# A change to a kernel

A Trainium2 kernel in raw Bass for eight cores. Each change is traced through the code before it is run; then its result is given, and at the end why.

## The inputs

From the reference program:

~~~python
D_MODEL = 1024
BATCH = 32
SEQ = 2048
DEPTH = 1
HEAD_DIM = 64
N_HEADS = D_MODEL // HEAD_DIM
NSA_HEADS = N_HEADS // 2
SB_HEADS = N_HEADS - NSA_HEADS
NSA_KV_GROUPS = 2
NSA_REP = NSA_HEADS // NSA_KV_GROUPS
CMP_BLOCK = 32
CMP_STRIDE = 16
CMP_HIDDEN = 256
SEL_BLOCK = 64
SEL_TOP = 8
SEL_QBLK = 32
WINDOW = 512
QBLK = 128
N_BUCKETS = 32
MAX_DISTANCE = 128
D_FF = 2816
CONV_WIDTH = 3
EPS = 1e-6
NEG_INF = -1e30
FORCED_BONUS = 1e6
NSA_WIDTH = NSA_HEADS * HEAD_DIM
SB_WIDTH = SB_HEADS * HEAD_DIM
KV_WIDTH = NSA_KV_GROUPS * HEAD_DIM
GATE_WIDTH = NSA_HEADS * 3
IN_SPLIT_SIZES = (NSA_WIDTH, KV_WIDTH, KV_WIDTH, KV_WIDTH, KV_WIDTH, KV_WIDTH, KV_WIDTH,
                  GATE_WIDTH, SB_WIDTH, SB_WIDTH, SB_WIDTH)
IN_COLS = sum(IN_SPLIT_SIZES)
def setup_inputs(seed: int = 0) -> dict:
    key = jax.random.key(seed)
    ks = jax.random.split(key, 24)
    f32 = jnp.float32
    L = DEPTH
    def normal(k, shape, scale):
        return jax.random.normal(k, shape, f32) * scale
    def gain(k, shape):
        return 1.0 + 0.02 * jax.random.normal(k, shape, f32)
    return {
        'x': normal(ks[0], (BATCH, SEQ, D_MODEL), 1.0),
        'norm1_w': gain(ks[1], (L, D_MODEL)),
        'w_in': normal(ks[2], (L, D_MODEL, IN_COLS), D_MODEL ** -0.5),
        'cmp_pos_k': normal(ks[3], (L, CMP_BLOCK, HEAD_DIM), 0.1),
        'cmp_pos_v': normal(ks[4], (L, CMP_BLOCK, HEAD_DIM), 0.1),
        'cmp_k_w1': normal(ks[5], (L, CMP_BLOCK * HEAD_DIM, CMP_HIDDEN), (CMP_BLOCK * HEAD_DIM) ** -0.5),
        'cmp_k_w2': normal(ks[6], (L, CMP_HIDDEN, HEAD_DIM), CMP_HIDDEN ** -0.5),
        'cmp_v_w1': normal(ks[7], (L, CMP_BLOCK * HEAD_DIM, CMP_HIDDEN), (CMP_BLOCK * HEAD_DIM) ** -0.5),
        'cmp_v_w2': normal(ks[8], (L, CMP_HIDDEN, HEAD_DIM), CMP_HIDDEN ** -0.5),
        'gate_b': normal(ks[9], (L, GATE_WIDTH), 0.01),
        'nsa_out_norm_w': gain(ks[10], (L, NSA_WIDTH)),
        'sb_out_norm_w': gain(ks[11], (L, SB_WIDTH)),
        'w_out': normal(ks[12], (L, D_MODEL, D_MODEL), D_MODEL ** -0.5),
        'norm2_w': gain(ks[13], (L, D_MODEL)),
        'w_up': normal(ks[14], (L, D_MODEL, 2 * D_FF), D_MODEL ** -0.5),
        'conv_w': normal(ks[15], (L, CONV_WIDTH, 2 * D_FF), CONV_WIDTH ** -0.5),
        'conv_b': normal(ks[16], (L, 2 * D_FF), 0.01),
        'w_down': normal(ks[17], (L, D_FF, D_MODEL), D_FF ** -0.5),
        'rel_bias': normal(ks[18], (N_BUCKETS, NSA_HEADS), 0.1),
        'final_norm_w': gain(ks[19], (D_MODEL,)),
    }
~~~

## The kernel

This version passes the check below. Parts that the changes do not touch are left out, as marked.

~~~python
import numpy as np
from contextlib import ExitStack
import concourse.bass as bass
import concourse.mybir as mybir
from concourse.bass_utils import run_bass_kernel_spmd
F32 = mybir.dt.float32
BF16 = mybir.dt.bfloat16
AF = mybir.ActivationFunctionType
ALU = mybir.AluOpType
AX = mybir.AxisListType
T = 2048
D = 1024
# ... lines 13 to 16 left out
ENGS = ['pe', 'act', 'dve', 'pool', 'sp']
# ... lines 18 to 21 left out
        self.eng, self.prio, self.grp, self.cost, self.r, self.w, self.ops = eng, prio, grp, cost, r, w, ops
        self.nbytes = 0
# ... lines 24 to 50 left out
def list_schedule(tasks):
# ... lines 52 to 76 left out
    busy = {e: 0.0 for e in ENGS}
# ... lines 78 to 85 left out
    while events:
        now = events[0][0]
        while events and events[0][0] <= now + 1e-9:
# ... lines 89 to 91 left out
            elif kind == 1:
# ... lines 93 to 100 left out
                else:
                    _hpush(avail[t.eng], (t.prio, i))
        for ei, e in enumerate(ENGS):
            if idle[e] and avail[e]:
                _, i = _hpop(avail[e])
                t = tasks[i]
                order.append(i)
                log.append((now, now + t.cost, e, t.prio, i))
                end = now + t.cost
                idle[e] = False
# ... lines 111 to 118 stand in the diff
                    npred[j] -= 1
                    lat = 0.0 if (tasks[j].eng == e and e == 'pe') else 0.1
                    f = end if lat == 0.0 else fin + lat
                    ready_t[j] = max(ready_t[j], f)
                    if npred[j] == 0:
                        _hpush(events, (max(now, ready_t[j]), 1, j))
    assert len(order) == n, (len(order), n)
    list_schedule.last = (now, busy)
# ... lines 127 to 129 left out
class Sched:
# ... lines 131 to 138 left out
        self.rec = None
        self.prio = 0.0
# ... lines 141 to 151 left out
        for (src, v) in deps:
# ... lines 153 to 158 left out
        for src, v in best.items():
# ... lines 160 to 170 left out
    def brk(self):
        self.grp += 1
# ... lines 173 to 180 left out
    def op(self, eng, fn, r=(), w=(), cost=0.3):
# ... lines 182 to 196 left out
    def dma(self, eng, out, in_, slot, r=(), w=(), nbytes=262144):
        if self.rec is not None:
            t = Task(eng, self.prio, self.grp, 0.55 if eng == 'pool' else 0.06, set(r), set(w), [(out, in_, slot, r, w)])
            t.nbytes = nbytes
            self.rec.append(t)
            self.brk()
            return
        waits = self._waits(eng, self._collect(r, w))
        n = self.dcnt.get(slot, 0) + 1
        self.dcnt[slot] = n
        src = ('dma', slot)
        self.prog[eng].append((waits, (lambda e, o=out, i=in_: e.dma_start(out=o, in_=i)), (src, n)))
        self._record((src, n), r, w)
    def flush(self):
        tasks, self.rec = self.rec, None
        order = list_schedule(tasks)
        for i in order:
# ... lines 214 to 216 left out
            elif t.nbytes:
                out, in_, slot, r, w = t.ops[0]
# ... lines 219 to 222 left out
    def barrier(self):
        latest = []
        for e in ENGS:
            if self.cnt[e] > 0:
                latest.append((e, self.cnt[e] - 1))
        for slot, n in self.dcnt.items():
            latest.append((('dma', slot), n))
        for e in ENGS:
            waits = self._waits(e, latest)
            if waits:
                self.prog[e].append((waits, None, None))
        self.lastw.clear()
        self.readers.clear()
    def emit(self, nc, st):
# ... lines 237 to 245 left out
        def wait_of(src, v):
            if isinstance(src, tuple):
                return getsem(src), 16 * v
            k = rank[src][v]
            return getsem((src, k // CH)), k % CH + 1
        plan = {}
        for e in ENGS:
            lst = []
            for waits, fn, opid in self.prog[e]:
                ws = [wait_of(s, v) for (s, v) in waits]
                inc = None
                if fn is not None:
                    src, v = opid
                    if isinstance(src, tuple):
                        inc = (getsem(src), 16)
                    elif v in rank[src]:
                        k = rank[src][v]
                        inc = (getsem((src, k // CH)), 1)
# ... lines 264 to 289 left out
class Arena:
# ... lines 291 to 293 left out
        self.off = 0
        self.peak = 0
    def mark(self):
        return self.off
    def release(self, m):
        self.off = m
    def alloc(self, shape, dtype, parts=128):
# ... lines 301 to 371 left out
def _prep_weights(inp):
# ... lines 373 to 405 left out
    cp = np.stack([cw[0], cw[1], cw[2], cb], axis=1).reshape(44, 128, 4).transpose(1, 0, 2)
# ... lines 407 to 409 left out
def build_program(nseq):
    nc = bass.Bass("TRN2", target_bir_lowering=False)
    S = Sched()
# ... lines 413 to 422 left out
    b31_d = din('b31', (1, 8))
    cblk_d = din('c_blk', (32, 2048))
    ccm_d = din('c_cmask', (128, 256))
# ... lines 426 to 428 left out
    wdn_d = din('w_down_r', (22, 128, 1024))
    wout_d = din('w_out_r', (8, 128, 1024))
    w1_d = din('w1r', (128, 32, 256))
    w2k_d = din('w2k_r', (128, 2, 128))
    w2v_d = din('w2v_r', (128, 2, 64))
    posT_d = din('posT', (128, 32))
    n1_d = din('norm1_w', (1, 1024))
# ... lines 436 to 438 left out
    gb_d = din('gate_b', (1, 24))
    cp_d = din('convp', (128, 44, 4))
    cid_d = din('c_ident', (128, 128))
    ctri_d = din('c_tri', (128, 128))
    ctrx_d = din('c_trix', (128, 128))
    cone_d = din('c_ones2', (128, 128))
    onT_d = din('onormT', (128, 8))
    cstr_d = din('c_strict', (128, 128))
    cwc_d = din('c_wincorr', (128, 128))
    covl_d = din('c_ovl', (128, 32))
# ... lines 449 to 453 left out
    A = Arena(arena_t, NEL)
    PSA = st.enter_context(nc.psum_tensor("ps", [128, 8, 512], F32))
    PS = [PSA[:, i, :] for i in range(8)]
    def psf(b):
        return PS[b]
    def psb(b):
        return PS[b].bitcast(BF16)
    def nel(ap):
        k = 1
        for q_ in ap.shape[1:]:
# ... lines 464 to 470 stand in the diff
    def act(out, in_, func, r, w, bias=None, scale=None, accum=None, eng='act'):
        kw = {}
        if bias is not None:
            kw['bias'] = bias
        if scale is not None:
            kw['scale'] = scale
        if accum is not None:
            kw['accum_out'] = accum
        S.op('act', lambda e, o=out, i=in_, f=func, k=kw: e.activation(out=o, in_=i, func=f, **k), r=r, w=w, cost=0.18 + 0.00084 * nel(out) + (0.2 if accum is not None else 0.0))
    def vcost(eng, out, *ins):
        per = 0.0021 if eng == 'pool' else (0.00053 if all(q_.dtype == BF16 for q_ in (out,) + ins) else 0.00106)
        return 0.16 + per * nel(out)
    def tt(eng, out, in0, in1, op, r, w):
        S.op(eng, lambda e, o=out, a=in0, b=in1, p=op: e.tensor_tensor(out=o, in0=a, in1=b, op=p), r=r, w=w, cost=vcost(eng, out, in0, in1))
# ... lines 485 to 489 left out
    def stt(eng, out, in0, scalar, in1, op0, op1, r, w):
        S.op(eng, lambda e, o=out, a=in0, s=scalar, b=in1, p0=op0, p1=op1: e.scalar_tensor_tensor(out=o, in0=a, scalar=s, in1=b, op0=p0, op1=p1), r=r, w=w, cost=vcost(eng, out, in0))
    def cp(eng, out, in_, r, w):
        if eng == 'act':
            S.op('act', lambda e, o=out, i=in_: e.copy(out=o, in_=i), r=r, w=w, cost=0.18 + 0.00084 * nel(out))
        else:
            S.op(eng, lambda e, o=out, i=in_: e.tensor_copy(out=o, in_=i), r=r, w=w, cost=vcost(eng, out, in_))
# ... lines 497 to 507 left out
    def run_sched(items):
        ev = {}
        for k, stages in enumerate(items):
            for (lag, prio, fn) in stages:
                ev.setdefault(k + lag, []).append((prio, k, len(ev), fn))
# ... lines 513 to 515 left out
    def memset(eng, ap, val, w):
        S.op(eng, lambda e, a=ap, v=val: e.memset(a, v), r=(), w=w, cost=0.1 + 0.0005 * nel(ap))
    def recip(v, key):
        S.op('dve', lambda e, v=v: e.reciprocal(out=v, in_=v), r=[key], w=[key], cost=0.17 + 0.0011 * nel(v))
    def reduce_add(out, in_, r, w):
        S.op('dve', lambda e, o=out, i=in_: e.tensor_reduce(out=o, in_=i, axis=AX.X, op=ALU.add), r=r, w=w, cost=0.16 + 0.00106 * nel(in_))
    ident = A.alloc([128], BF16)
    tri = A.alloc([128], BF16)
    trix = A.alloc([128], BF16)
    ones2 = A.alloc([128], F32)
# ... lines 526 to 532 stand in the diff
    corr = A.alloc([8, 256], BF16)
    vcA = A.alloc([2, 97], BF16)
    b31c = A.alloc([8], F32)
    gateb = A.alloc([24], F32)
    convp = A.alloc([44, 4], F32)
    normw1 = A.alloc([1024], F32)
    onormw = A.alloc([512], F32)
    w2k = A.alloc([2, 128], BF16)
    w2v = A.alloc([2, 64], BF16)
    cbrow = A.alloc([256], F32)
# ... lines 543 to 596 stand in the diff
            mlp_plan.append(wup_d[j].rearrange("p a b -> p (a b)"))
            mlp_plan.append(wup_d[22 + j].rearrange("p a b -> p (a b)"))
    wstate = {'issued': 0, 'next': 0, 'mlp': 0}
    def w_load(src):
        k = wstate['issued']
        S.dma('pool', ws[k % NWS], src, slot='ws%d' % (k % NWS), w=[('ws', k % NWS)], nbytes=262144)
        wstate['issued'] = k + 1
    def w_issue():
        k = wstate['mlp']
        if k < len(mlp_plan):
            wstate['mlp'] = k + 1
            w_load(mlp_plan[k])
    def w_get():
        k = wstate['next']
        wstate['next'] = k + 1
        assert k < wstate['issued']
        return ws[k % NWS].rearrange("p (a b) -> p a b", a=8), ('ws', k % NWS)
    lo64, hi64 = slice(0, 64), slice(64, 128)
    groups = {}
    def buf(group, shape, dtype, keys):
        o0 = A.off
# ... lines 618 to 624 stand in the diff
            for (p0, p1, pk) in live:
                if p0 < o1 and o0 < p1:
                    old.extend(k for k in pk if k not in keys)
                    if p0 < o0:
                        keep.append((p0, o0, pk))
                    if o1 < p1:
                        keep.append((o1, p1, pk))
                else:
                    keep.append((p0, p1, pk))
            S.fence(old, keys)
            live[:] = keep + [(o0, o1, keys)]
    R4 = range(4)
    r1 = A.mark()
# ... lines 638 to 643 left out
    kcvcT = buf('att1', [16, 33, 2], BF16, ['kcvc', 'kch'])
# ... lines 645 to 665 left out
    w1sb = buf('w1', [32, 256], BF16, ['w1sb'])
# ... lines 667 to 676 left out
    assert A.off <= r3
    A.release(r3)
# ... lines 679 to 681 left out
    r3w = A.mark()
    Eb = [buf('s', [2, 512], BF16, [('E', k)]) for k in range(3)]
    SPb = [buf('s', [2, 512], BF16, [('SP', k)]) for k in range(3)]
    Xb = [buf('s', [2, 512], BF16, [('X', k)]) for k in range(3)]
    osb = [buf('s', [512], F32, [('osb', k)]) for k in range(2)]
    rsd = buf('s', [512], F32, ['rsd'])
    r_end = A.mark()
# ... lines 689 to 695 stand in the diff
    hb = [buf('out', [1024], F32, [('hb', k)]) for k in range(3)]
    hxb = [buf('out', [1024], F32, [('hx', k)]) for k in range(2)]
    hub = [buf('out', [1024], BF16, [('hu', k)]) for k in range(2)]
    normw2 = buf('out', [1024], F32, ['normw2'])
    assert A.off <= r3, (A.off, r3)
    A.release(r1)
    actL = buf('mlp', [16, 1024], BF16, [('act', j) for j in range(16)])
    assert A.off <= r2
    A.release(r2c)
    actH = buf('mlp', [6, 1024], BF16, [('act', j) for j in range(16, 22)])
    dxb = [buf('mlp', [1024], F32, [('dx', k)]) for k in range(2)]
    dob = [buf('mlp', [1024], F32, [('do', k)]) for k in range(2)]
    normwf = buf('mlp', [1024], F32, ['normwf'])
    assert A.off <= r3, (A.off, r3)
# ... lines 710 to 718 stand in the diff
    ub0 = [buf('x0', [1024], BF16, [('ub0', k)]) for k in range(2)]
# ... lines 720 to 725 stand in the diff
        return ring[pos['f'] % len(ring)]
    def evac(eng, dst, src, scale, rk, wk):
        if eng == 'act':
            act(dst, src, AF.Copy, rk, wk, scale=scale)
        else:
            ts('dve', dst, src, scale, None, ALU.mult, None, rk, wk)
    def chain(bk, n, l_fn, r_fn, rk):
        for dc in range(8):
            if dc == 4:
                S.brk()
                S.prio += 1.0
            mm(psf(bk)[:, 0:n], l_fn(dc), r_fn(dc), dc == 0, dc == 7, rk, [('ps', bk)])
        S.brk()
    def proj_F(Q, ch, ring, engs, parts):
        def go():
            w_load(win_d[ch].rearrange("p a b -> p (a b)"))
            wch, wk = w_get()
            bk = fbank(ring)
            chain(bk, 512, lambda dc: wch[:, dc, :], lambda dc: uT[:, dc, :], [wk, 'uT'])
            eng = engs[pos['f'] % len(engs)]
            for (dst, src, scale, keyw) in parts:
                evac(eng, dst, src(psf(bk)), scale, [('ps', bk)], [keyw])
        return go
    def norm1_units(b, Q, ring):
        units = []
        for il in range(4):
            def mk(il=il):
                i = 4 * Q + il
                xb, kx = xb4[il % 2], ('xb4', il % 2)
                ub, ku = ub3[il % 2], ('ub', il % 2)
                if Q == 0:
                    xb, kx = xb0[il % 3], ('xb0', il % 3)
                    ub, ku = ub0[il % 2], ('ub0', il % 2)
                kr = ('rstd', i)
                rc = rstd[:, i:i + 1]
                def go():
                    S.dma('sp', xb, x_d[b, 128 * i:128 * i + 128, :], slot='y%d' % (il % 3 if Q == 0 else 4 + il % 2), w=[kx], nbytes=524288)
                    if Q <= 1:
                        act(ub, xb, AF.Square, [kx], [ku, kr], accum=rc)
                    else:
                        tt('dve', xsq, xb, xb, ALU.mult, [kx], ['xsq'])
                        reduce_add(rc, xsq, ['xsq'], [kr])
                    rsq(rc, 1.0 / D, kr)
                    stt('dve', ub, xb, rc, normw1, ALU.mult, ALU.mult, [kx, kr, 'normw1'], [ku])
                    bk = fbank(ring)
                    S.brk()
                    for dc in range(8):
                        tp(psb(bk)[:, dc * 128:(dc + 1) * 128], ub[:, dc * 128:(dc + 1) * 128], ident, [ku, 'ident'], [('ps', bk)])
                    S.brk()
                    cp('dve', uT[:, :, 128 * il:128 * il + 128], psb(bk).rearrange("p (a b) -> p a b", a=8), [('ps', bk)], ['uT'])
# ... lines 776 to 778 left out
    def projn_units(Q, ring, engs):
# ... lines 780 to 786 left out
        for il in range(4):
            def mk(il=il):
                i = 4 * Q + il
                def go():
                    bk = fbank(ring)
                    chain(bk, 280, lambda dc: uT[:, dc, 128 * il:128 * il + 128], lambda dc: wta[:, dc, :], ['wta', 'uT'])
                    cp('dve', vAll[:, i, :, :, 0:64], psf(bk)[:, 0:256].rearrange("p (v g d) -> p v g d", v=2, g=2), [('ps', bk)], [('va', Q)])
                    tt('dve', gT[:, i, :], psf(bk)[:, 256:280], gateb, ALU.add, [('ps', bk), 'gateb'], [('gT', Q)])
                    if il == 3:
                        gv = gT[:, 4 * Q:4 * Q + 4, :]
                        act(gv, gv, AF.Exp, [('gT', Q)], [('gT', Q)], scale=-1.0)
                        ts('dve', gv, gv, 1.0, None, ALU.add, None, [('gT', Q)], [('gT', Q)])
                        recip(gv, ('gT', Q))
                return go
# ... lines 801 to 808 stand in the diff
                if i % 8 == 0:
                    S.brk()
# ... lines 811 to 817 stand in the diff
            tt('dve', gx, psf(bk)[:, 0:256], cbrow, ALU.add, [('ps', bk), 'cbrow'], ['gx'])
            tt('dve', gt_, gx, gx, ALU.mult, ['gx'], ['gt'])
            ts('dve', gt_, gt_, 0.044715, 1.0, ALU.mult, ALU.add, ['gt'], ['gt'])
            tt('dve', gt_, gt_, gx, ALU.mult, ['gt', 'gx'], ['gt'])
            act(gt_, gt_, AF.Exp, ['gt'], ['gt'], scale=-1.5957691216057308)
            ts('dve', gt_, gt_, 1.0, None, ALU.add, None, ['gt'], ['gt'])
            recip(gt_, 'gt')
            tt('dve', gel, gx, gt_, ALU.mult, ['gx', 'gt'], ['gel'])
        def c2():
            bk = fbank(ring)
            for hcc in range(2):
                tp(psb(bk)[:, 128 * hcc:128 * hcc + 128], gel[:, 128 * hcc:128 * hcc + 128], ident, ['gel', 'ident'], [('ps', bk)])
            S.brk()
            cp('dve', geluT.rearrange("p a b -> p (a b)"), psb(bk)[:, 0:256], [('ps', bk)], ['geluT'])
        def c3():
            bk = fbank(ring)
# ... lines 834 to 839 left out
        def c4():
            bk = fbank(ring)
# ... lines 842 to 849 left out
    def projs_units(Q, ring, engs):
# ... lines 851 to 853 left out
        for il in range(4):
            def mk(il=il):
                i = 4 * Q + il
                def go():
                    bk = fbank(ring)
                    chain(bk, 512, lambda dc: uT[:, dc, 128 * il:128 * il + 128], lambda dc: wtb[:, dc, :], ['wtb', 'uT'])
                    cp(engs[pos['f'] % len(engs)], vS[:, i, :], psf(bk), [('ps', bk)], [('vs', Q)])
# ... lines 861 to 870 left out
    def zslot():
        pos['z'] += 1
        return 2 * (pos['z'] % 2)
# ... lines 874 to 895 left out
    def topk(g, Q, ring):
# ... lines 897 to 903 left out
        bk = fbank(ring)
# ... lines 905 to 909 left out
    def headnorm(g, Q, ring):
# ... lines 911 to 917 left out
        bk = fbank(ring)
# ... lines 919 to 926 left out
        S.prio = p0 + lag
    def cmp_item(Q, g, rp, k_, ring):
        def go(p0):
            zb = zslot()
# ... lines 931 to 952 left out
    def att_item(Q, g, rp, branch, segs, first, last, k_, ring):
        def go(p0):
            zb = zslot()
# ... lines 956 to 961 left out
            for e in range(2):
# ... lines 963 to 969 left out
                for (c, t0, t1) in segs:
                    a0, a1 = max(t0, c - 4 * Q), min(t1, c + 1 - 4 * Q)
                    if a0 <= a1:
                        o0 = a0 + 4 * Q - c
# ... lines 974 to 1001 left out
    def nsa_items(Q, ring):
        items = []
        for branch, gs in ((2, (0,)), (0, (0,)), (2, (1,)), (0, (1,)), (1, (0, 1))):
            for g in gs:
                for rp in range(2):
                    if branch == 0:
                        items.append(cmp_item(Q, g, rp, len(items), ring))
                        continue
                    sl = win_segs(Q) if branch == 2 else [[(c, max(0, c - 4 * Q), 3)] for c in range(4 * Q + 4)]
                    for n_, segs in enumerate(sl):
                        items.append(att_item(Q, g, rp, branch, segs, n_ == 0, n_ == len(sl) - 1, len(items), ring))
        return items
# ... lines 1014 to 1020 stand in the diff
            first = (c == 4 * Q + 3)
            zk = [('ps', zb), ('ps', zb + 1)]
            ck = [('ps', 4), ('ps', 5)]
            hs = [lo64, hi64]
            at(p0, 0)
            for e in range(2):
                mm(psf(zb + e)[:, lo:512], ksbT[hs[e], hp, 128 * c:128 * c + 128], qsT[hs[e], hp, lo:512], True, not diag, [('kb', c // 4, hp), ('qs', hp)], [zk[e]], half=True)
            if diag:
                for e in range(2):
                    mm(psf(zb + e)[:, lo:lo + 128], ident, strict, False, True, ['ident', 'strict'], [zk[e]])
            act(E[:, :, lo:512], PSA[:, zb:zb + 2, lo:512], AF.Exp, zk, [kE])
            act(SP[:, :, lo:512], E[:, :, lo:512], AF.Ln, [kE], [kS], bias=1.0)
            at(p0, 1)
# ... lines 1034 to 1056 left out
    def sb_items(Q, ring):
        items = []
# ... lines 1059 to 1081 left out
    def out_units(b, i, ring, busy):
        h_, kh = hb[i % 3], ('hb', i % 3)
        xb, kx = hxb[i % 2], ('hx', i % 2)
        ub, ku = hub[i % 2], ('hu', i % 2)
        rc, kr = rstd[:, i:i + 1], ('rstd', i)
        def u_h(half):
            def go():
                if half == 0:
                    S.dma('sp', xb, x_d[b, 128 * i:128 * i + 128, :], slot='hx%d' % (i % 2), w=[kx], nbytes=524288)
                bk = fbank(ring)
                for c in range(8):
                    if c == 4:
                        S.brk()
                        S.prio += 1.0
                    mm(psf(bk), mixT[:, c, 128 * i:128 * i + 128], wout[:, c, 512 * half:512 * half + 512], c == 0, c == 7, [('mix', i // 4), 'wout'], [('ps', bk)])
                S.brk()
                sl = slice(512 * half, 512 * half + 512)
                tt('dve', h_[:, sl], psf(bk), xb[:, sl], ALU.add, [('ps', bk), kx], [kh])
            return go
        def u_n():
            S.dma('sp', out_d[b, 128 * i:128 * i + 128, :], h_, slot='hst%d' % (i % 3), r=[kh], w=[('outh', i)], nbytes=524288)
            if busy:
                tt('pool', xb, h_, h_, ALU.mult, [kh], [kx])
                reduce_add(rc, xb, [kx], [kr])
            else:
                act(ub, h_, AF.Square, [kh], [ku, kr], accum=rc)
            rsq(rc, 1.0 / D, kr)
            stt('dve', ub, h_, rc, normw2, ALU.mult, ALU.mult, [kh, kr, 'normw2'], [ku])
        def u_t():
            bk = fbank(ring)
            S.brk()
# ... lines 1113 to 1119 stand in the diff
        seq = []
        for k in range(len(us) + 1):
            if k < len(us):
                seq += us[k][:3]
            if k > 0:
                seq.append(us[k - 1][3])
        return seq
    def actT(j):
        return actL[:, j, :] if j < 16 else actH[:, j - 16, :]
# ... lines 1129 to 1164 stand in the diff
        for tl in range(8):
            i = 8 * blk + tl
            for half in range(2):
                def go(p0, tl=tl, i=i, half=half):
                    xb, kx = dxb[i % 2], ('dx', i % 2)
                    ob, ko = dob[i % 2], ('do', i % 2)
                    kf = ('fx', i)
                    if half == 0:
                        S.dma('sp', xb, out_d[b, 128 * i:128 * i + 128, :], slot='dx%d' % (i % 2), r=[('outh', i)], w=[kx], nbytes=524288)
                    pb = 4 + (2 * tl + half) % 4
                    at(p0, 0)
                    for j in range(22):
                        if j in (8, 16, 20):
                            S.brk()
                        mm(psf(pb), actT(j)[:, 128 * tl:128 * tl + 128], wdn[:, j, 512 * half:512 * half + 512], j == 0, j == 21, [('act', j), ('wdn', j)], [('ps', pb)])
                    S.brk()
                    sl = slice(512 * half, 512 * half + 512)
                    tt('dve', xb[:, sl], psf(pb), xb[:, sl], ALU.add, [('ps', pb), kx], [kx])
                    if half == 1:
                        act(ob, xb, AF.Square, [kx], [ko, kf], accum=fx[:, i:i + 1])
                        rsq(fx[:, i:i + 1], 1.0 / D, kf)
                        stt('dve', ob, xb, fx[:, i:i + 1], normwf, ALU.mult, ALU.mult, [kx, kf, 'normwf'], [ko])
                        S.dma('sp', out_d[b, 128 * i:128 * i + 128, :], ob, slot='ost%d' % (i % 2), r=[ko], w=[('outf', i), ('outh', i)], nbytes=524288)
                items.append(go)
        return items
    def prelude(b, ring):
        def p0():
            claim('att1')
            claim('x0')
            S.dma('pool', wta.rearrange("p a b -> p (a b)"), wta_d.rearrange("p a b -> p (a b)"), slot='wta', w=['wta'], nbytes=573440)
            for g in range(2):
                S.dma('pool', ksA[64:96, g, :], cblk_d, slot='blk%d' % g, w=['ksM'])
            memset('dve', kwA[64:96].rearrange("p a b c -> p (a b c)").bitcast(F32), 0.0, [('kw', 0), ('kw', 1)])
# ... lines 1198 to 1217 stand in the diff
            u_()
        claim('sbq')
# ... lines 1220 to 1226 stand in the diff
                claim('w1')
                claim('x')
            claim('s')
            units = projqk_units(Q, range(nh, 4), RS, ['dve'])
            if Q < 3:
                cu = comp_units(Q + 1, RS)
                def c_1(cu=cu):
                    claim('c')
                    cu[1]()
                units += [cu[0]] + norm1_units(b, Q + 1, RS) + projn_units(Q + 1, RS, ['act', 'dve'] if Q == 0 else ['dve']) + [c_1] + cu[2:]
            else:
                def o_0():
                    claim('u2')
# ... lines 1240 to 1246 stand in the diff
        wstate['mlp'] = 0
        for _ in range(NWS):
            w_issue()
        for u_ in out_seq(b, range(12, 16), [4, 5, 6, 7], False):
            pos['p'] += 1.0
            S.brk()
            S.prio = pos['p']
            u_()
        claim('mlp')
        S.dma('sp', normwf, nf_d[0:1, :].partition_broadcast(128), slot='nwf', w=['normwf'], nbytes=524288)
        for blk in range(2):
            weave(up_items(b, blk), [], [])
            last = blk == 1 and b + 1 < nseq
            weave(down_items(b, blk), [(prelude(b + 1, RP), 0.0, 1.0)] if last else [], [])
    S.flush()
    model = (round(list_schedule.last[0], 1), {e: round(v, 1) for e, v in list_schedule.last[1].items()})
    S.barrier()
# ... lines 1264 to 1284 left out
~~~

## The check

Each version is built for the chip and then run in the instruction-level simulator with its race detector on. The run must end, and the outputs must be finite and agree with the reference within bounds. A version can fail by a data race, a semaphore race, a deadlock, NaN or inf, wrong values, a read of memory that it has not written, or a refusal by the build. The simulator fills memory that was never written with NaN and refuses most reads of bytes that still belong to an earlier tile.

## Change 1, to the kernel above

~~~diff
--- before.py
+++ after.py
@@ -111,8 +111,9 @@
                 busy[e] += t.cost
                 _hpush(events, (end, 0, ei))
                 if t.nbytes:
-                    dma_free[0] = max(dma_free[0], end) + t.nbytes / 2.0e5
-                    fin = dma_free[0] + 2.0
+                    d0 = max(dma_free[0], end)
+                    dma_free[0] = d0 + t.nbytes / 2.4e5
+                    fin = d0 + 2.0 + t.nbytes / 1.2e5
                 else:
                     fin = end + (0.12 if e == 'pe' else 0.0)
                 for j in succ[i]:
@@ -464,7 +465,7 @@
             k *= q_
         return k
     def mm(out, lhsT, rhs, start, stop, r, w, skip=False, half=False):
-        c_ = max(0.07, 0.00045 * nel(out)) * (0.5 if half else 1.0)
+        c_ = max(0.07, 0.00043 * nel(out)) * (0.5 if half else 1.0)
         S.op('pe', lambda e, o=out, l=lhsT, rr=rhs, s0=start, s1=stop, sk=skip: e.matmul(o, lhsT=l, rhs=rr, start=s0, stop=s1, skip_group_check=sk), r=r, w=w, cost=c_)
     def tp(out, in_, idn, r, w):
         S.op('pe', lambda e, o=out, i=in_, d=idn: e.transpose(o, i, d), r=r, w=w, cost=0.12)
@@ -526,7 +527,6 @@
     onormT = A.alloc([8], F32)
     strict = A.alloc([128], BF16)
     wincorr = A.alloc([128], BF16)
-    onescol = A.alloc([2], BF16)
     band = A.alloc([224], BF16)
     patc = A.alloc([8, 512], BF16)
     addc = A.alloc([16, 32], F32)
@@ -543,54 +543,54 @@
     ws = [A.alloc([1024], BF16) for _ in range(NWS)]
     rstd = A.alloc([16], F32)
     m_common = A.mark()
+    S.rec = []
+    S.prio = 1.0
     def ld(eng, dst, src, slot, wkey):
-        S.dma(eng, dst, src, slot=slot, w=[wkey])
+        S.dma(eng, dst, src, slot=slot, w=wkey if isinstance(wkey, list) else [wkey], nbytes=512 * nel(dst))
+    vck = [('vc', Q) for Q in range(4)]
+    S.prio = -2.0
     ld('pool', ident, cid_d, 'c0', 'ident')
-    ld('pool', tri, ctri_d, 'c1', 'tri')
-    ld('pool', trix, ctrx_d, 'c20', 'trix')
-    ld('sp', ones2, cone_d, 'c21', 'ones2')
-    ld('sp', onormT, onT_d, 'c22', 'onormT')
-    ld('pool', strict, cstr_d, 'c2', 'strict')
+    ld('sp', normw1, n1_d[0:1, :].partition_broadcast(128), 'c10', 'normw1')
+    S.prio = 1.0
+    memset('dve', vcA[:, :, 64:65], 1.0, vck)
+    memset('dve', vcA[0:1, :, 64:65], 0.0, vck)
+    ld('sp', gateb, gb_d[0:1, :].partition_broadcast(128), 'c8', 'gateb')
+    ld('sp', b31c, b31_d[0:1, :].partition_broadcast(128), 'c17', 'b31c')
     ld('pool', wincorr, cwc_d, 'c3', 'wincorr')
     ld('pool', band[0:42], cbd_d, 'c4', 'band')
     ld('sp', addc.rearrange("p a b -> p (a b)"), cadd_d, 'c5', 'addc')
-    ld('pool', vcA[:, 0, 65:97], covl_d, 'c6', 'vcA')
-    ld('pool', vcA[:, 1, 65:97], covl_d, 'c7', 'vcA')
-    ld('sp', gateb, gb_d[0:1, :].partition_broadcast(128), 'c8', 'gateb')
-    ld('sp', convp.rearrange("p a b -> p (a b)"), cp_d.rearrange("p a b -> p (a b)"), 'c9', 'convp')
-    ld('sp', normw1, n1_d[0:1, :].partition_broadcast(128), 'c10', 'normw1')
+    ld('pool', vcA[:, 0, 65:97], covl_d, 'c6', vck)
+    ld('pool', vcA[:, 1, 65:97], covl_d, 'c7', vck)
     ld('sp', onormw, on_d[0:1, 0:512].partition_broadcast(128), 'c13', 'onormw')
     ld('pool', w2k.rearrange("p a b -> p (a b)"), w2k_d.rearrange("p a b -> p (a b)"), 'c14', 'w2k')
     ld('pool', w2v.rearrange("p a b -> p (a b)"), w2v_d.rearrange("p a b -> p (a b)"), 'c15', 'w2v')
-    memset('dve', onescol, 1.0, ['onescol'])
-    memset('dve', vcA[:, :, 64:65], 1.0, ['vcA'])
-    memset('dve', vcA[0:1, :, 64:65], 0.0, ['vcA'])
     m0 = A.mark()
     corg = A.alloc([8, 256], F32)
     patg = A.alloc([8, 512], F32)
     cmk = A.alloc([256], F32)
     pmk = A.alloc([512], F32)
-    w1sb = A.alloc([32, 256], BF16)
-    ld('sp', b31c, b31_d[0:1, :].partition_broadcast(128), 'c17', 'b31c')
+    posT = A.alloc([32], BF16)
+    posB = A.alloc([32, 64], BF16)
+    m0e = A.mark()
+    A.release(m0)
+    ld('pool', posT, posT_d, 'c16', 'posT')
     ld('sp', corg.rearrange("p a b -> p (a b)"), cor_d.rearrange("p a b -> p (a b)"), 'c18', 'corg')
+    ld('sp', cmk, ccm_d, 'c23', 'cmk')
     ld('sp', patg[0:42].rearrange("p a b -> p (a b)"), pat_d.rearrange("p a b -> p (a b)"), 'c19', 'patg')
-    ld('sp', cmk, ccm_d, 'c23', 'cmk')
     ld('sp', pmk[0:42], cpm_d, 'c24', 'pmk')
-    S.dma('pool', w1sb.rearrange("p a b -> p (a b)"), w1_d.rearrange("p a b -> p (a b)"), slot='w1', w=['w1sb'])
     for h in range(8):
         stt('dve', corr[:, h, :], corg[:, h, :], b31c[:, h:h + 1], cmk, ALU.subtract, ALU.add, ['corg', 'b31c', 'cmk'], ['corr'])
+    for h in range(8):
         stt('dve', patc[0:42, h, :], patg[0:42, h, :], b31c[0:42, h:h + 1], pmk[0:42], ALU.subtract, ALU.add, ['patg', 'b31c', 'pmk'], ['patc'])
-    posT = A.alloc([32], BF16)
-    posB = A.alloc([32, 64], BF16)
-    ld('pool', posT, posT_d, 'c16', 'posT')
     cp('dve', posB, posT.unsqueeze(2).to_broadcast([128, 32, 64]), ['posT'], ['posB'])
-    for i in range(32):
-        for kv in range(2):
-            rows = slice(64 * kv, 64 * kv + 64)
-            mm(psf(0)[rows, 0:256], posB[rows, i, :], w1sb[rows, i, :], i == 0, i == 31, ['w1sb', 'posB'], [('ps', 0)], skip=True)
-    cp('dve', cbrow, psf(0)[:, 0:256], [('ps', 0)], ['cbrow'])
-    S.barrier()
-    A.release(m0)
+    S.prio = 2.0
+    ld('pool', tri, ctri_d, 'c1', 'tri')
+    ld('pool', trix, ctrx_d, 'c20', 'trix')
+    ld('pool', strict, cstr_d, 'c2', 'strict')
+    ld('sp', ones2, cone_d, 'c21', 'ones2')
+    ld('sp', onormT, onT_d, 'c22', 'onormT')
+    ld('sp', convp.rearrange("p a b -> p (a b)"), cp_d.rearrange("p a b -> p (a b)"), 'c9', 'convp')
+    S.prio = -1.0
     mlp_plan = []
     for blk in range(2):
         for j in range(22):
@@ -618,7 +618,7 @@
         ap = A.alloc(shape, dtype)
         groups.setdefault(group, []).append((o0, A.off, list(keys)))
         return ap
-    live = []
+    live = [(m0, m0e, ['corg', 'patg', 'cmk', 'pmk', 'posT', 'posB'])]
     def claim(group):
         for (o0, o1, keys) in groups[group]:
             old, keep = [], []
@@ -689,7 +689,7 @@
     A.release(r3w)
     wtb = buf('wtb', [8, 512], BF16, ['wtb'])
     A.release(r2)
-    u2T = buf('u2', [8, 2052], BF16, [('u2', i) for i in range(-1, 16)])
+    u2T = buf('u2', [8, 2048], BF16, [('u2', i) for i in range(16)])
     assert A.off <= r2b
     A.release(r2b)
     wout = buf('out', [8, 1024], BF16, ['wout'])
@@ -710,9 +710,11 @@
     A.release(r3)
     wdn = buf('mlp', [22, 1024], BF16, [('wdn', j) for j in range(22)])
     r3t = A.mark()
-    accg = [buf('mlp', [344], F32, [('acc', 0, k)]) for k in range(2)]
-    accv_ = [buf('mlp', [344], F32, [('acc', 1, k)]) for k in range(2)]
-    sil = [buf('mlp', [344], F32, [('sil', k)]) for k in range(2)]
+    accg = [buf('mlp', [1024], F32, [('acc', 0, k)]) for k in range(2)]
+    accv_ = [buf('mlp', [1024], F32, [('acc', 1, k)]) for k in range(2)]
+    assert A.off <= r_end
+    A.release(r3t)
+    w1s0 = buf('w10', [32, 256], BF16, ['w1s0'])
     assert A.off <= r_end
     A.release(r3t)
     xb0 = [buf('x0', [1024], F32, [('xb0', k)]) for k in range(3)]
@@ -720,6 +722,7 @@
     assert A.off <= r_end, (A.off, r_end)
     A.release(r_end)
     fx = A.alloc([16], F32)
+    halo = A.alloc([44, 2], F32)
     pos = {'p': 0.0, 'z': 0, 'f': 0, 'e': 0}
     def fbank(ring):
         pos['f'] += 1
@@ -801,8 +804,9 @@
             units.append(mk())
         return units
     def comp_units(Q, ring):
+        w1_, w1k = (w1s0, 'w1s0') if Q == 0 else (w1sb, 'w1sb')
         def c0():
-            S.dma('pool', w1sb.rearrange("p a b -> p (a b)"), w1_d.rearrange("p a b -> p (a b)"), slot='w1', w=['w1sb'], nbytes=2097152)
+            S.dma('pool', w1_.rearrange("p a b -> p (a b)"), w1_d.rearrange("p a b -> p (a b)"), slot=w1k, w=[w1k], nbytes=2097152)
         def c1():
             bk = fbank(ring)
             for i in range(32):
@@ -811,7 +815,7 @@
                     S.prio += 0.5
                 for kv in range(2):
                     rows = slice(64 * kv, 64 * kv + 64)
-                    mm(psf(bk)[rows, 0:256], kcvcT[rows, i % 16, i // 16:i // 16 + 32, :].rearrange("p n g -> p (n g)"), w1sb[rows, i, :], i == 0, i == 31, ['w1sb', 'kcvc', 'kch'], [('ps', bk)], skip=True, half=True)
+                    mm(psf(bk)[rows, 0:256], kcvcT[rows, i % 16, i // 16:i // 16 + 32, :].rearrange("p n g -> p (n g)"), w1_[rows, i, :], i == 0, i == 31, [w1k, 'kcvc', 'kch'], [('ps', bk)], skip=True, half=True)
             S.brk()
             if Q < 3:
                 cp('dve', kcvcT[:, :, 0, :], kcvcT[:, :, 32, :], ['kcvc'], ['kch'])
@@ -1014,7 +1018,7 @@
     def sb_item(Q, hp, c, k_, ring):
         def go(p0):
             lo = 128 * (max(c, 4 * Q) - 4 * Q)
-            zb = zslot()
+            zb = 0
             E, SP, X = Eb[k_ % 3], SPb[k_ % 3], Xb[k_ % 3]
             kE, kS, kX = ('E', k_ % 3), ('SP', k_ % 3), ('X', k_ % 3)
             diag = c >= 4 * Q
@@ -1113,7 +1117,7 @@
             for dc in range(8):
                 tp(psb(bk)[:, dc * 128:(dc + 1) * 128], ub[:, dc * 128:(dc + 1) * 128], ident, [ku, 'ident'], [('ps', bk)])
             S.brk()
-            cp('dve' if busy or i % 2 else 'act', u2T[:, :, 2 + 128 * i:2 + 128 * i + 128], psb(bk).rearrange("p (a b) -> p a b", a=8), [('ps', bk)], [('u2', i)])
+            cp('dve' if busy or i % 2 else 'act', u2T[:, :, 128 * i:128 * i + 128], psb(bk).rearrange("p (a b) -> p a b", a=8), [('ps', bk)], [('u2', i)])
         return [u_h(0), u_h(1), u_n, u_t]
     def out_seq(b, tiles, ring, busy):
         us = [out_units(b, i, ring, busy) for i in tiles]
@@ -1129,36 +1133,33 @@
     def up_items(b, blk):
         items = []
         for j in range(22):
-            o0 = 0
-            for t_, nt in enumerate((342, 341, 341)):
-                def go(p0, j=j, o0=o0, nt=nt, t_=t_):
-                    if t_ == 0:
-                        wcur[0] = w_get()
-                        wcur[1] = w_get()
-                    n_ = pos['e'] % 2
-                    pos['e'] += 1
-                    col0 = 1024 * blk + o0
-                    ku = [('u2', i) for i in range(max(-1, (col0 - 2) // 128), min(15, (col0 + nt - 1) // 128) + 1)]
-                    for which, pb, accs, fc in ((0, 0 + n_, accg, j), (1, 2 + n_, accv_, 22 + j)):
-                        wch, wk = wcur[which]
-                        G = psf(pb)
+            def go(p0, j=j):
+                n_ = j % 2
+                for which, accs, fc in ((0, accg, j), (1, accv_, 22 + j)):
+                    wch, wk = w_get()
+                    pb = 4 * n_ + 2 * which
+                    gk = [('ps', pb), ('ps', pb + 1)]
+                    for half in range(2):
                         at(p0, 0)
+                        c0 = 1024 * blk + 512 * half
                         for dc in range(8):
-                            mm(G[:, 0:nt + 2], wch[:, dc, :], u2T[:, dc, col0:col0 + nt + 2], dc == 0, dc == 7, [wk] + ku, [('ps', pb)])
-                        ac = accs[n_][:, 0:nt]
-                        ak = ('acc', which, n_)
-                        act(ac, G[:, 2:nt + 2], AF.Identity, [('ps', pb), 'convp'], [ak], bias=convp[:, fc, 3:4], scale=convp[:, fc, 2:3])
-                        stt('dve', ac, G[:, 1:nt + 1], convp[:, fc, 1:2], ac, ALU.mult, ALU.add, [('ps', pb), 'convp', ak], [ak])
-                        stt('dve', ac, G[:, 0:nt], convp[:, fc, 0:1], ac, ALU.mult, ALU.add, [('ps', pb), 'convp', ak], [ak])
-                    act(sil[n_][:, 0:nt], accg[n_][:, 0:nt], AF.Silu, [('acc', 0, n_)], [('sil', n_)])
-                    tt('pool', actT(j)[:, o0:o0 + nt], sil[n_][:, 0:nt], accv_[n_][:, 0:nt], ALU.mult, [('sil', n_), ('acc', 1, n_)], [('act', j)])
-                    if t_ == 2:
-                        w_issue()
-                        w_issue()
-                        if blk == 0:
-                            S.dma('pool', wdn[:, j, :], wdn_d[j], slot='wdn%d' % (j % 4), w=[('wdn', j)], nbytes=262144)
-                items.append(go)
-                o0 += nt
+                            mm(psf(pb + half), wch[:, dc, :], u2T[:, dc, c0:c0 + 512], dc == 0, dc == 7, [wk] + [('u2', i) for i in range(c0 // 128, c0 // 128 + 4)], [gk[half]])
+                    G = PSA[:, pb:pb + 2, :].rearrange("p a b -> p (a b)")
+                    ac, ak = accs[n_], ('acc', which, n_)
+                    act(ac, G, AF.Identity, gk + ['convp'], [ak], bias=convp[:, fc, 3:4], scale=convp[:, fc, 2:3])
+                    stt('dve', ac[:, 1:1024], G[:, 0:1023], convp[:, fc, 1:2], ac[:, 1:1024], ALU.mult, ALU.add, gk + ['convp', ak], [ak])
+                    stt('dve', ac[:, 2:1024], G[:, 0:1022], convp[:, fc, 0:1], ac[:, 2:1024], ALU.mult, ALU.add, gk + ['convp', ak], [ak])
+                    if blk == 0:
+                        cp('dve', halo[:, fc, :], G[:, 1022:1024], gk + [ak], [('halo', fc)])
+                    else:
+                        stt('dve', ac[:, 0:2], halo[:, fc, :], convp[:, fc, 0:1], ac[:, 0:2], ALU.mult, ALU.add, [('halo', fc), 'convp', ak], [ak])
+                        stt('dve', ac[:, 0:1], halo[:, fc, 1:2], convp[:, fc, 1:2], ac[:, 0:1], ALU.mult, ALU.add, [('halo', fc), 'convp', ak], [ak])
+                    w_issue()
+                act(accg[n_], accg[n_], AF.Silu, [('acc', 0, n_)], [('acc', 0, n_)])
+                tt('pool', actT(j), accg[n_], accv_[n_], ALU.mult, [('acc', 0, n_), ('acc', 1, n_)], [('act', j)])
+                if blk == 0:
+                    S.dma('pool', wdn[:, j, :], wdn_d[j], slot='wdn%d' % (j % 4), r=[('act', max(0, j - 2))], w=[('wdn', j)], nbytes=262144)
+            items.append(go)
         return items
     def down_items(b, blk):
         items = []
@@ -1198,20 +1199,27 @@
             memset('dve', qa[64:96].rearrange("p a b -> p (a b)").bitcast(F32), 0.0, [('qm', 0), ('qm', 1)])
             memset('dve', vAll[:, :, :, :, 64:65], 1.0, [('va', Q) for Q in range(4)])
             memset('dve', kcvcT[:, :, 0:1, :], 0.0, ['kch'])
-        return [p0] + norm1_units(b, 0, ring) + projn_units(0, ring, ['act', 'dve'])
-    wcur = [None, None]
+        def p1():
+            claim('w10')
+            comp_units(0, ring)[0]()
+        def p2():
+            bk = fbank(ring)
+            for i in range(32):
+                for kv in range(2):
+                    rows = slice(64 * kv, 64 * kv + 64)
+                    mm(psf(bk)[rows, 0:256], posB[rows, i, :], w1s0[rows, i, :], i == 0, i == 31, ['w1s0', 'posB'], [('ps', bk)], skip=True, half=True)
+            S.brk()
+            cp('dve', cbrow, psf(bk)[:, 0:256], [('ps', bk)], ['cbrow'])
+        return [p0] + norm1_units(b, 0, ring) + [p1] + projn_units(0, ring, ['act', 'dve']) + ([p2] if b == 0 else [])
     RP = [0, 1, 2, 3]
-    S.rec = []
     for u_ in prelude(0, RP):
         S.brk()
         u_()
-    F1 = (3.0, 1.2, 0.8, 0.95)
+    F1 = (1.4, 0.8, 0.7, 0.95)
     for b in range(nseq):
         S.prio = pos['p'] + 0.5
         claim('mix')
-        claim('w1')
         cu = comp_units(0, [4, 5, 6, 7])
-        cu[0]()
         claim('c')
         for u_ in cu[1:]:
             S.brk()
@@ -1220,7 +1228,7 @@
         for Q in range(4):
             claim('n')
             claim('wtb')
-            RN, RS = [6, 7], [7]
+            RN, RS = [6, 7], [2, 3, 7]
             nh = (4, 1, 1, 1)[Q]
             weave(nsa_items(Q, RN), [(projs_units(Q, RN, ['dve', 'act']) + projqk_units(Q, range(nh), RN, ['dve', 'act']), 0.0, 0.85)], RN)
             if Q < 3:
@@ -1240,7 +1248,6 @@
                     claim('out')
                     S.dma('pool', wout, wout_d.rearrange("c p n -> p c n"), slot='wout', w=['wout'], nbytes=2097152)
                     S.dma('sp', normw2, n2_d[0:1, :].partition_broadcast(128), slot='nw2', w=['normw2'], nbytes=524288)
-                    memset('dve', u2T[:, :, 0:2], 0.0, [('u2', -1)])
                 units += [o_0]
                 units += out_seq(b, range(12), RS, True)
             weave(sb_items(Q, RS), [(units, 0.0, F1[Q])], RS)
~~~

### Trace

1. Hunks in order.
 - The DMA time model in `list_schedule` and the `mm` cost change.
 - `onescol` goes.
 - Setup loads move into the recording with priorities, and `vcA` is keyed `('vc', Q)`. The cbrow matmuls and `S.barrier()` leave setup.
 - `live` is seeded with m0..m0e.
 - u2T shrinks to 2048 columns.
 - `accg`/`accv_` grow to 1024 and `sil` goes. `w1s0` (group `w10`) and `halo` are new.
 - `comp_units` picks `w1s0` at Q 0.
 - `sb_item` is fixed to banks 0 and 1, with RS = [2, 3, 7].
 - `up_items` uses 2-bank outputs and a saved halo.
 - The prelude gains `p1` and `p2`.
 - The loop loses `claim('w1')`, and the u2 pad memset goes.

2. Scheduler. Do new costs change which edges exist? `fin` and `c_` set only times; a task enters when `npred[j] == 0`, and the per-engine order is read from that order. Any cost gives an order in which every predecessor comes first, so no cycle of waits can come from it.

3. The barrier. Its waits covered every constant. Now each reader must name the key. Printed readers do: `[ku, 'ident']`, `'normw1'`, `'gateb'`, `['ident', 'strict']`, `'convp'`, `'cbrow'`. The readers of `patc`, `corr`, `band`, `addc`, `w2k` and `vcA` stand in left-out lines, so their keys cannot be checked. The four `vck` names match a per-Q key scheme. Among the writers, memset, memset, DMA c6 and DMA c7 all write the same keys and are chained.

4. Setup scratch. Bytes: corg 8192, patg 16384, cmk 1024, pmk 2048, posT 64, posB 64·32·2 = 4096. The sum is 31808, with posB at m0+27712. `A.release(m0)` makes r1 equal m0. `p2` reads posB after `claim('att1')` in `p0`; does an att1 buffer overwrite it? The allocation right after r1 is left out. `A.release(r1)` followed by `actL` (16·1024·2 = 32768 bytes) with `assert A.off <= r2` shows r1..r2 holds at least 32768. mixT is 8 × 2048 bf16 = 32768, stays live until the out units beside u2T at r2, and is dead once `actL` is claimed. That fits mixT lying at r1 in group `mix`. `claim('mix')` comes after the prelude, and the seeded `live` entry makes it fence on `posB`, so the p2 reads come first.

5. `p2` and `w1s0`. `p1` claims `w10` after all four norm1 units, which used xb0/ub0 in the same bytes: 3·4096 + 2·2048 = 16384, and w1s0 is 32·256·2 = 16384. The claim fences the x0 keys. The DMA writes `w1s0`; p2 reads `['w1s0', 'posB']`, and cbrow is written under its own key before c1 reads it. For b = 1, p2 is skipped, cbrow persists in common space, and w1s0 is loaded again over the acc buffers, fenced through `live`.

6. Is the dropped `claim('w1')` at Q 0 missed? c1 of Q 0 uses `w1_ = w1s0`, and `claim('w1')` still precedes Q+1's `cu[0]`. Later claims over w1s0 bytes fence on its key, and c1 is recorded before `claim('n')`. `claim('c')` comes before c1, but gx depends on c1's PSUM result, after all w1s0 reads.

7. p2's PSUM. Rows 0-63 and 64-127 of one bank each open with start. The Trainium skill states that the clear covers bank × quadrants written, so the two halves do not clear each other. The form of the matmul is that of c1.

8. `up_items`, j = 0: n_ = 0, which 0 uses banks 0,1 and which 1 uses 2,3. j = 1 uses 4,5 and 6,7; j = 21 uses 4..7. Each half writes 512 fp32, one bank. ACT reads `G` across two banks of 1024 fp32; the skill says one instruction may read several PSUM banks. Could ACT and DVE read one bank at once? Each `stt` lists `ak`, written by the `act`, so it waits for it. `cp` of halo lists `gk + [ak]` and also follows. Later PE writes wait on readers of both keys. Each `stt` on `G` has a single PSUM input; GpSimd touches only SBUF.

9. Conv values. Tap 2 plus bias cover 0..1023. Tap 1 adds G[0..1022] to ac[1..1023], tap 0 adds G[0..1021] to ac[2..1023]. In block 1, ac[0] += w0·halo[0] + w1·halo[1], and ac[1] += w0·halo[1]. Halo holds columns 1022 and 1023, so this is the causal result. In block 0 the missing taps are zero, as the removed pad gave. Halo is written in block 0 under `('halo', fc)` before block 1 reads it. In-place `stt` has out and in1 at the same addresses.

10. Weight ring. Each `which` calls `w_get`, records 16 matmuls, then `w_issue`. After the first get, issued = NWS, so load NWS lands in slot 0, the slot just read; its key orders it behind those matmuls. The last issues stop at `len(mlp_plan)` = 88, and gets are 2·22·2 = 88.

11. wdn. The DMA now also reads `('act', max(0, j-2))`. At j = 0 that key is written by the `tt` recorded just before, at j = 21 by j = 19. No cycle. Slots `wdn%d` are shared as j mod 4, and that sharing is untouched.

12. Space. accg + accv_ is 4·4096 = 16384 from r3t, equal to the x0 set that met `r_end`. u2T shrinks by 64 bytes. halo adds 352 bytes after fx, and onescol frees a few. The arena limit line is left out; the growth is small.

13. zb = 0 keeps keys ps 0 and 1, ck keeps 4 and 5, and fill units recorded between the sb items take 2, 3 and 7 under their keys. Does anything bypass the keys on 2 and 3? Att items with zslot 2 key them through the same names. The bank 6 use of `sb_item` is in unseen lines, outside RS = [2, 3, 7].

14. Semaphores. Slot `w1` becomes `w1s0` and `w1sb`, one more. The total and the allocation lie in left-out lines. Reuses of each of these two slots are ordered by the same write key.

15. Weighing. No printed line gives a fault. The riskiest new access is p2's read of posB after the first claims; the seeded `live` entry, fenced by the later `claim('mix')`, closes it, and the unseen key lists of constant readers remain. The forecast is that the version passes.

Verdict before the run: it passes the check (chance of passing: 80 in 100).

### Result

The version passed the check.

## Why change 1 passed

A near version failed with a data race:

~~~text
PsumBankConflict: PSUM bank conflict (core 0): Activation READ(ps) and the earlier DVE READ(ps) both use PSUM bank 1, partitions 0-31, and nothing orders them: the earlier instruction is DVE instruction #844 and engine Activation is only synchronized with DVE instructions through #842.
Prior Instruction I-49664 : DVE TensorCopy out=[dt.float32@arena_set+52654:[[53000, 128], [1, 2]]] in=[dt.float32@ps_set+1022:[[4096, 128], [1, 2]]] 
[cut]
~~~

From that version to this one (the hunks that bear on the fault; 10 others are left out):

~~~diff
--- before.py
+++ after.py
@@ -1148,5 +1151,5 @@
                     stt('dve', ac[:, 2:1024], G[:, 0:1022], convp[:, fc, 0:1], ac[:, 2:1024], ALU.mult, ALU.add, gk + ['convp', ak], [ak])
                     if blk == 0:
-                        cp('dve', halo[:, fc, :], G[:, 1022:1024], gk, [('halo', fc)])
+                        cp('dve', halo[:, fc, :], G[:, 1022:1024], gk + [ak], [('halo', fc)])
                     else:
                         stt('dve', ac[:, 0:2], halo[:, fc, :], convp[:, fc, 0:1], ac[:, 0:2], ALU.mult, ALU.add, [('halo', fc), 'convp', ak], [ak])
~~~

The easiest place to break is the halo save in `up_items`. For even j and `which` 0, `G` is banks 0 and 1. `act(ac, G, AF.Identity, gk + ['convp'], [ak], ...)` reads both banks on ScalarE, and the copy reads `G[:, 1022:1024]`, the end of bank 1, on VectorE.

The near version wrote `cp('dve', halo[:, fc, :], G[:, 1022:1024], gk, [('halo', fc)])`. Both instructions then only read the keys in `gk`, so nothing ordered them, and the list scheduler was free to put the copy first. The message fits: a DVE TensorCopy with input at `ps_set+1022`, two elements, is the earlier access, and Activation had waited on DVE only through #842, not #844. The Activation instruction is cut off; the Identity `act` of the same item is the likely partner, since a later refill of the bank waits for its readers.

Here the reads are `gk + [ak]`. `act` writes `ak`, so the copy waits for it, and for the two `stt` that rewrite `ak`. The rule comes from the message and from the Trainium skill's PSUM page: two engines may not use one bank and quadrant at once, reads against reads included. On a chip that page measures a collision error and mostly wrong data for colliding readers; the near version there is not run.

The trace in hindsight. The forecast was right. Step 8 decided it: it asked whether ACT and DVE could read one bank at once and closed it with `gk + [ak]`, the text by which this line differs from the near version's.

Step 10 is false in "issued = NWS, so load NWS lands in slot 0". Only `wstate['mlp']` is reset in printed lines; `issued` and `next` keep running, so the pieces that `proj_F` loads and takes through the same ring already count when the first sequence's MLP begins, and in a second sequence the 88 earlier loads count too. If M pieces were taken before, load M + NWS lands in slot M % NWS, the one just read. Its conclusion and the 88 hold.

Step 4 guessed where mixT lies, and steps 3, 12 and 14 left constant readers, the arena limit and the semaphore total to left-out lines. The pass settles those doubts for the build and the simulator only.

To carry over. When a change adds a second engine's read of a PSUM bank in a dependency-keyed scheduler, check that the keys order the two readers, for example by a key that one writes and the other reads, because two reads of the same key alone leave the bank conflict unordered.
